# A change to a kernel

A Trainium2 kernel in raw Bass. Each change is traced through the code before it is run; then its result is given, and at the end why.

## The inputs

From the reference program:

~~~python
D_MODEL = 1024
BATCH = 1
SEQ = 256
DEPTH = 1
CHUNK = 64
Q_BLOCK = 128
RET_HEADS = 4
RET_HEAD_DIM = 128
RET_WIDTH = RET_HEADS * RET_HEAD_DIM
FOX_HEADS = 8
FOX_HEAD_DIM = 64
FOX_WIDTH = FOX_HEADS * FOX_HEAD_DIM
MIX_WIDTH = RET_WIDTH + FOX_WIDTH
IN_PROJ_WIDTH = 4 * RET_WIDTH + 3 * FOX_WIDTH + FOX_HEADS
ROPE_BASE = 10000.0
N_EXPERTS = 32
TOP_K = 4
D_FF = D_MODEL
SWIGLU_ALPHA = 1.702
SWIGLU_LIMIT = 7.0
EXPERT_BLOCK = 256
RMS_EPS = 1e-5
GN_EPS = 1e-5
kernel_name = "hybrid_retention_fox_moe_block"
_drawn_inputs = setup_inputs
def setup_inputs(seed: int = 0) -> dict:
    key = jax.random.key(seed)
    ks = jax.random.split(key, 14)
    f32 = jnp.float32
    x = jax.random.normal(ks[0], (BATCH, SEQ, D_MODEL), f32)
    norm_mix_g = 1.0 + 0.02 * jax.random.normal(ks[1], (DEPTH, D_MODEL), f32)
    w_in = jax.random.normal(ks[2], (DEPTH, D_MODEL, IN_PROJ_WIDTH), f32) * D_MODEL ** -0.5
    b_forget = jax.random.uniform(ks[3], (DEPTH, FOX_HEADS), f32, minval=1.0, maxval=6.0)
    w_out = jax.random.normal(ks[4], (DEPTH, MIX_WIDTH, D_MODEL), f32) * MIX_WIDTH ** -0.5
    norm_ffn_g = 1.0 + 0.02 * jax.random.normal(ks[5], (DEPTH, D_MODEL), f32)
    w_router = jax.random.normal(ks[6], (DEPTH, D_MODEL, N_EXPERTS), f32) * D_MODEL ** -0.5
    b_router = 0.01 * jax.random.normal(ks[7], (DEPTH, N_EXPERTS), f32)
    w_exp_in = jax.random.normal(ks[8], (DEPTH, N_EXPERTS, D_MODEL, 2 * D_FF), f32) * D_MODEL ** -0.5
    b_exp_in = 0.01 * jax.random.normal(ks[9], (DEPTH, N_EXPERTS, 2 * D_FF), f32)
    w_exp_out = jax.random.normal(ks[10], (DEPTH, N_EXPERTS, D_FF, D_MODEL), f32) * D_FF ** -0.5
    b_exp_out = 0.01 * jax.random.normal(ks[11], (DEPTH, N_EXPERTS, D_MODEL), f32)
    norm_final_g = 1.0 + 0.02 * jax.random.normal(ks[12], (D_MODEL,), f32)
    return {"x": x, "norm_mix_g": norm_mix_g, "w_in": w_in, "b_forget": b_forget,
            "w_out": w_out, "norm_ffn_g": norm_ffn_g, "w_router": w_router,
            "b_router": b_router, "w_exp_in": w_exp_in, "b_exp_in": b_exp_in,
            "w_exp_out": w_exp_out, "b_exp_out": b_exp_out, "norm_final_g": norm_final_g}
def setup_inputs(seed=0):
    import zlib
    import numpy as np
    out = dict(_drawn_inputs(seed))
    spreads = {}
    factors = {'b_exp_in': 8.0, 'b_exp_out': 8.0, 'norm_final_g': 2.886}
    for name, (base, spread) in spreads.items():
        noise = np.random.default_rng([zlib.crc32(name.encode()), seed]).standard_normal(out[name].shape)
        drawn = base * np.exp(spread * noise) if base else spread * noise
        out[name] = __import__('jax').numpy.asarray(drawn.astype(out[name].dtype))
    for name, factor in factors.items():
        out[name] = (out[name] * factor).astype(out[name].dtype)
    return out
~~~

## The kernel

This version passes the check below. Parts that the changes do not touch are left out, as marked.

~~~python
from contextlib import ExitStack
import numpy as np
import concourse.bass as bass
from concourse import mybir
F32 = mybir.dt.float32
BF16 = mybir.dt.bfloat16
I32 = mybir.dt.int32
U32 = mybir.dt.uint32
ALU = mybir.AluOpType
ACT = mybir.ActivationFunctionType
AX = mybir.AxisListType
P = 128
SEQ, DM = 256, 1024
TT = SEQ // P
KC = DM // P
NW = 512
RET_HEADS, RET_D = 4, 128
FOX_HEADS, FOX_D = 8, 64
CHUNK = 64
EXPERTS, TOP_K = 32, 4
SLOTS = 64
ROUNDS = SEQ // SLOTS
UNPICKED = 1024.0
RMS_EPS = GN_EPS = 1e-5
LIMIT, ALPHA = 7.0, 1.702
MASKED = -1e30
CONST_COLS = [("ident", P), ("before", P), ("ones", P), ("causal", P), ("cos", TT * 64),
              ("sin", TT * 64), ("negsin", TT * 64), ("decay", RET_HEADS * 384),
              ("slot_ids", 4 * SLOTS), ("expert_ids", EXPERTS), ("piece_row", EXPERTS + 2)]
CONST_AT = {}
_n = 0
for _name, _w in CONST_COLS:
    CONST_AT[_name] = (_n, _w)
    _n += _w
CONST_W = _n
def constant_table():
    t = np.zeros((P, CONST_W), np.float32)
    def put(name, a):
        at, w = CONST_AT[name]
        t[:a.shape[0], at:at + w] = a.reshape(a.shape[0], w)
# ... lines 41 to 54 left out
    for key0, query0, at, n in ((0, 0, 0, SEQ), (P, P, SEQ, P)):
# ... lines 56 to 65 left out
    rows = np.zeros((P, EXPERTS + 2), np.float32)
    rows[:3 * EXPERTS, :EXPERTS] = np.tile(np.eye(EXPERTS), (3, 1))
    put("piece_row", rows)
    return t
GROUPS = (
    [("gT", "act"), ("uT0", "act"), ("uT1", "dve"), ("uT2", "act"), ("uT3", "dve")]
    + [("fq0", "act"), ("fq1", "act"), ("fz", "dve"), ("fk0", "act"), ("fk1", "act")]
# ... lines 73 to 80 left out
    + [(f"rs{h}", "dve") for h in range(RET_HEADS)]
    + [("rg0", "act"), ("rg1", "act"), ("pv0", "act"), ("pv1", "act")]
    + [("ro0", "dve"), ("ro1", "dve"), ("rT0", "act"), ("rT1", "act")]
    + [(f"out{g}", "dve") for g in range(4)]
    + [("vT00", "act"), ("vT01", "act"), ("logits0", "dve")]
    + [("vT10", "act"), ("vT11", "dve"), ("logits1", "dve"), ("pos", "dve")]
)
GROUP_AT = {name: n for n, (name, _) in enumerate(GROUPS)}
BANKS = 8
QK_GROUPS = [(0, 0, 4, P), (0, 4, 4, P)] + [(1, 2 * j, 2, SEQ) for j in range(4)]
PT_GROUPS = [(0, 0, 0), (0, 0, 4), (1, 0, 0), (1, 0, 4), (1, 1, 0), (1, 1, 4)]
CHUNKS = [("fq", 2048, 0), ("fk", 2560, 1), ("rq", 0, 2), ("rk", 512, 3),
          ("fv", 3072, 0), ("rv", 1024, 1), ("rg", 1536, 2)]
FZ_COL = 3584
SLOT_OF = {name: s for name, _, s in CHUNKS}
OUT_ORDER = [4, 5, 6, 7, 0, 1, 2, 3]
ARENA = {
# ... lines 98 to 104 left out
    "rot": (18432, 1024), "rsc": (18432, 1536),
    "g_ffn": (0, 1024), "g_final": (1024, 1024),
    "bias": (8192, 3072), "bias_rest": (2048, 3072), "bias_rows": (11264, 1536), "bias_part": (12800, 1536),
    "u": (5120, 2048), "u_rest": (2048, 2048), "u_parts": (16384, 3072), "vT": (14336, 2048),
    "xT": (8192, 512), "gm": (8704, 512), "lc": (9216, 512), "lg": (9728, 512), "sg": (10240, 512),
    "act": (10752, 512), "actT": (4096, 512), "cab": (4608, 512), "gs": (7168, 512), "y": (7680, 512),
    "onehot": (12800, 256), "gated": (13056, 256), "result": (5120, 2048),
}
ARENA_W = 19968
ROOT_COLS = [slice(0, 2), slice(2, 6), slice(6, 10), slice(10, 11), slice(11, 12), slice(12, 14)]
RING_W2 = KC * 2 * DM
RING_W = RING_W2 + KC * DM
def build(nc, x, norm_mix_g, w_in, b_forget, w_out, norm_ffn_g, w_router, b_router,
          w_exp_in, b_exp_in, w_exp_out, b_exp_out, norm_final_g, table, out):
    with ExitStack() as ctx:
        def sb(name, shape, dt=F32):
            return ctx.enter_context(nc.sbuf_tensor(name, shape, dt))
        def sem(name):
            return ctx.enter_context(nc.semaphore(name))
        ring = sb("ring", [P, RING_W])
        arena = sb("arena", [P, ARENA_W])
        const = sb("const", [P, CONST_W])
        acc = sb("acc", [P, TT, DM])
        mixT = sb("mixT", [P, KC, SEQ])
        w_z = sb("w_z", [P, KC, FOX_HEADS])
        g_rows = sb("g_rows", [KC, P])
        g_mix = sb("g_mix", [P, KC])
        ident_h = sb("ident_h", [P, P], BF16)
        before_h = sb("before_h", [P, P], BF16)
        ones_h = sb("ones_h", [P, P], BF16)
        causal_h = sb("causal_h", [P, P], BF16)
        b_fox = sb("b_fox", [FOX_HEADS, 1])
        w_rt = sb("w_rt", [P, KC, EXPERTS])
        b_rt = sb("b_rt", [P, EXPERTS])
        ss = sb("ss", [P, 2 * TT])
# ... lines 140 to 145 left out
        inv_root = sb("inv_root", [P, 14])
        root_t = sb("root_t", [P, 14])
        root_sqrt = sb("root_sqrt", [P, 14])
        logits = sb("logits", [P, TT, EXPERTS])
        top_v = sb("top_v", [P, TT, 8])
        top_i = sb("top_i", [P, TT, 8], U32)
        gate4 = sb("gate4", [P, TT, TOP_K])
# ... lines 153 to 158 left out
        most = sb("most", [1, 1], I32)
        sel = sb("sel", [P, TT, SLOTS], BF16)
        sel_row = sb("sel_row", [3 * EXPERTS, SLOTS], BF16)
        psum = ctx.enter_context(nc.psum_tensor("psum", [P, BANKS, NW], F32))
        def area(name, *shape):
            at, w = ARENA[name]
            v = arena[:, at:at + w]
            if len(shape) == 2:
                v = v.rearrange("p (a b) -> p a b", a=shape[0])
            if len(shape) == 3:
                v = v.rearrange("p (a b c) -> p a b c", a=shape[0], b=shape[1])
            return v
        def c(name):
            at, w = CONST_AT[name]
            return const[:, at:at + w]
        ident, before, ones, causal = c("ident"), c("before"), c("ones"), c("causal")
        cos, sin, negsin = (c(n).rearrange("p (t j) -> p t j", t=TT) for n in ("cos", "sin", "negsin"))
        decay = c("decay").rearrange("p (h j) -> p h j", h=RET_HEADS)
        slot_ids, expert_ids, piece_row = c("slot_ids"), c("expert_ids"), c("piece_row")
        uT = area("uT", KC, SEQ)
        xn = area("xn", TT, DM)
        fq, fk, fv = (area(n, TT, NW) for n in ("fq", "fk", "fv"))
        rq, rk, rv, rg, eg, on = (area(n, TT, NW) for n in ("rq", "rk", "rv", "rg", "eg", "on"))
# ... lines 182 to 188 left out
        onehot, gated = (area(n).rearrange("p (t j e) -> p t j e", t=TT, j=TOP_K) for n in ("onehot", "gated"))
        p_w, pT_w = area("p"), area("pT")
        pT0 = pT_w[:, 0:2048].rearrange("p (h t) -> p h t", h=FOX_HEADS)
        pT1 = pT_w[:, 2048:3072].rearrange("p (h t) -> p h t", h=FOX_HEADS)
        vT = area("vT", KC, SEQ)
        u = area("u", TT, DM)
        u_rest = area("u_rest", TT, DM)
        u_parts = area("u_parts").bitcast(BF16).rearrange("p (s t d) -> p s t d", s=3, t=TT)
        bias, bias_rest = area("bias"), area("bias_rest")
        bias_rows, bias_part = area("bias_rows").bitcast(BF16), area("bias_part").bitcast(BF16)
# ... lines 199 to 202 left out
        result = area("result", TT, DM)
        w1 = ring[:, 0:RING_W2].rearrange("p (k n) -> p k n", k=KC)
        w2 = ring[:, RING_W2:].rearrange("p (k n) -> p k n", k=KC)
        def chunk_ap(name):
            s = SLOT_OF[name]
            return ring[:, s * KC * NW:(s + 1) * KC * NW].rearrange("p (k n) -> p k n", k=KC)
        x_in, const_in, tables_in, gain_in, small_in = ([sem(f"x_in{t}") for t in range(TT)], sem("const_in"),
                                                        sem("tables_in"), sem("gain_in"), sem("small_in"))
# ... lines 211 to 214 left out
        psum_full = sem("psum_full")
        freed = {"act": sem("freed_by_act"), "dve": sem("freed_by_dve")}
        dve_done, act_done = sem("dve_done"), sem("act_done")
        xn_ready, aug_zero, gate_f, neg_f = sem("xn_ready"), sem("aug_zero"), sem("gate_f"), sem("neg_f")
        z_abs, z_ln = sem("z_abs"), sem("z_ln")
        max_ready, p_ready, p_norm = sem("max_ready"), sem("p_ready"), sem("p_norm")
        fkz = sem("fkz")
        ron_ready, h_done, sq_done = sem("ron_ready"), sem("h_done"), sem("sq_done")
        u_ready, rows_ready, pool_done = sem("u_ready"), sem("rows_ready"), sem("pool_done")
        topv_ready, gexp_ready, picked_ready, routed = (
            sem("topv_ready"), sem("gexp_ready"), sem("picked_ready"), sem("routed"))
        w1_in = [sem(f"w1_in{k}") for k in range(KC)]
# ... lines 227 to 232 left out
        aT_done, actT_ready, gs_ready, cT_done, cab_ready = (
            sem("aT_done"), sem("actT_ready"), sem("gs_ready"), sem("cT_done"), sem("cab_ready"))
        y_done, y_ready, comb_done, comb_added = sem("y_done"), sem("y_ready"), sem("comb_done"), sem("comb_added")
        root_ready, seed_ready = sem("root_ready"), sem("seed_ready")
        moved, stored, round_stored = sem("moved"), sem("stored"), sem("round_stored")
        final_sq, final_w, final_seed, final_step, final_ready = (
            sem("final_sq"), sem("final_w"), sem("final_seed"), sem("final_step"), sem("final_ready"))
        x_dram = x[0].rearrange("(t p) d -> p t d", p=P)
        out_dram = out[0].rearrange("(t p) d -> p t d", p=P)
        w_in_dram = w_in[0].rearrange("(k p) n -> p k n", p=P)
        w_out_dram = w_out[0].rearrange("(k p) n -> p k n", p=P)
        def bank(name):
            return psum[:, GROUP_AT[name] % BANKS, :]
        def drained(name):
            n = GROUP_AT[name]
            return sum(1 for _, e in GROUPS[:n + 1] if e == GROUPS[n][1])
        def full(name):
            return GROUP_AT[name] + 1
        def free_bank(eng, name):
            n = GROUP_AT[name] - BANKS
            if n >= 0:
                before_name, reader = GROUPS[n]
                eng.wait_ge(freed[reader], drained(before_name))
        Y = GROUP_AT["pos"] % BANKS
        H0, CB = [b for b in range(0, BANKS, 2) if Y not in (b, b + 1)][:2]
        H1 = H0 + 1
        XT, CT, AT = [b for b in range(BANKS) if b not in (Y, H0, H1, CB, CB + 1)]
        block = ctx.enter_context(nc.Block())
        def rounds(eng, body):
            need = eng.alloc_register(f"need_{eng.engine.name}")
            eng.reg_mov(need, SLOTS)
            with eng.Fori(0, ROUNDS) as r:
                with eng.If(eng.snap(need) > r * SLOTS):
                    body(r)
                    eng.wait_ge(routed, 1)
                    eng.reg_load(need, most[0:1, 0:1])
        @block.sync
        def _(sp):
            def load_chunk(name):
                col = {n: cc for n, cc, _ in CHUNKS}[name]
                sp.dma_start(chunk_ap(name), w_in_dram[:, :, col:col + NW]).then_inc(chunk_in[name], 16)
            for t in range(TT):
                sp.dma_start(acc[:, t, :], x_dram[:, t, :]).then_inc(x_in[t], 16)
            for name in ("fq", "fk", "rq", "rk"):
                load_chunk(name)
            for j in range(2):
                k0 = OUT_ORDER[4 * j]
                sp.dma_start(w2[:, 4 * j:4 * j + 4, :], w_out_dram[:, k0:k0 + 4, :]).then_inc(wout_in[j], 16)
            for name, gone in (("fv", "fq1"), ("rv", "fk1"), ("rg", "rq1")):
                sp.wait_ge(psum_full, full(gone))
                load_chunk(name)
            def one_round(r):
                with sp.Fori(0, EXPERTS) as e:
                    i = r * EXPERTS + e
                    for k in range(KC):
                        sp.wait_ge(w1_used, KC * i + k + 1)
                        sp.dma_start(w1[:, k, :], w_exp_in[0, e, k * P:(k + 1) * P, :]).then_inc(w1_in[k], 16)
                    for k in range(KC):
                        if k < KC - 1:
                            sp.wait_ge(w2_used, (KC - 1) * i + k + 1)
                        else:
                            sp.wait_ge(psum_full, full("out3"))
                            sp.wait_ge(y_done, i + 1)
                        sp.dma_start(w2[:, k, :], w_exp_out[0, e, k * P:(k + 1) * P, :]).then_inc(w2_in[k], 16)
                for t in range(TT):
                    sp.wait_ge(final_ready, TT * r + t + 1)
                    sp.dma_start(out_dram[:, t, :], result[:, t, :]).then_inc(stored, 16)
                sp.wait_ge(stored, 16 * TT * r + 16 * TT)
                sp.sem_inc(round_stored, 1)
            rounds(sp, one_round)
        @block.gpsimd
        def _(pool):
# ... lines 305 to 332 left out
            pool.wait_ge(pool_done, 2)
            nc.gpsimd.memset(y, 0.0).then_inc(pool_done, 1)
            pool.wait_ge(pool_done, 3)
            nc.gpsimd.tensor_copy(bias_rows[0:EXPERTS, :], bias_part[0:EXPERTS, :]).then_inc(pool_done, 1)
            pool.wait_ge(pool_done, 4)
            nc.gpsimd.tensor_copy(bias_part[0:n, :], bias_rest[0:n, :]).then_inc(pool_done, 1)
            pool.wait_ge(pool_done, 5)
            nc.gpsimd.tensor_copy(bias_rows[EXPERTS:2 * EXPERTS, :], bias_part[EXPERTS:2 * EXPERTS, :]).then_inc(rows_ready, 1)
            nc.gpsimd.tensor_tensor(bias_rows[2 * EXPERTS:n, :], bias_rest[2 * EXPERTS:n, :],
                                    bias_part[2 * EXPERTS:n, :], ALU.subtract).then_inc(rows_ready, 1)
        @block.tensor
        def _(pe):
# ... lines 345 to 347 left out
            def transposes(name, pieces):
                for j, piece in enumerate(pieces):
                    ins = nc.tensor.transpose(bank(name)[:, j * P:(j + 1) * P], piece, ident)
                ins.then_inc(psum_full, 1)
            def project(name):
                pe.wait_ge(chunk_in[name], 16)
                for t in range(TT):
                    free_bank(pe, f"{name}{t}")
                    for k in range(KC):
                        ins = mm(bank(f"{name}{t}"), uT[:, k, t * P:(t + 1) * P], chunk_ap(name)[:, k, :],
                                 start=(k == 0), stop=(k == KC - 1))
                    ins.then_inc(psum_full, 1)
            pe.wait_ge(const_in, 16)
            pe.wait_ge(gain_in, 16)
            nc.tensor.transpose(bank("gT")[:, 0:KC], g_rows[:, :], ident[0:KC, 0:KC]).then_inc(psum_full, 1)
            pe.wait_ge(xn_ready, TT)
            for g in range(4):
                transposes(f"uT{g}", [xn[:, t, k * P:(k + 1) * P] for k in (2 * g, 2 * g + 1) for t in range(TT)])
# ... lines 366 to 453 left out
            def out_chunk(j, t):
                for n in range(2):
                    ins = mm(bank(f"out{2 * t + n}"), mixT[:, OUT_ORDER[j], t * P:(t + 1) * P],
                             w2[:, j, n * NW:(n + 1) * NW], start=(j == 0), stop=(j == KC - 1))
                    if j == KC - 1:
                        ins.then_inc(psum_full, 1)
                return ins
# ... lines 461 to 472 left out
            pe.wait_ge(wout_in[1], 16)
            for j in range(4, KC):
                out_chunk(j, 0)
            for j in range(4, KC):
                ins = out_chunk(j, 1)
                if j < KC - 1:
                    ins.then_inc(w2_used, 1)
            for t in range(TT):
                pe.wait_ge(u_ready, t + 1)
                for g in range(2):
                    free_bank(pe, f"vT{t}{g}")
                    transposes(f"vT{t}{g}", [u[:, t, k * P:(k + 1) * P] for k in range(4 * g, 4 * g + 4)])
                free_bank(pe, f"logits{t}")
                for k in range(KC):
                    if k % 4 == 0:
                        name = f"vT{t}{k // 4}"
                        pe.wait_ge(freed[GROUPS[GROUP_AT[name]][1]], drained(name))
                    ins = mm(bank(f"logits{t}")[:, 0:EXPERTS], vT[:, k, t * P:(t + 1) * P],
                             w_rt[:, k, :], start=(k == 0), stop=(k == KC - 1))
                ins.then_inc(psum_full, 1)
            pe.wait_ge(halves_ready, 4)
            pe.wait_ge(picked_ready, 2)
            free_bank(pe, "pos")
# ... lines 496 to 501 left out
            def gather():
                for k in range(KC):
                    n = 0
                    for s in range(3):
                        for t in range(TT):
                            ins = mm(psum[:, XT, k * SLOTS:(k + 1) * SLOTS], u_parts[:, s, t, k * P:(k + 1) * P],
                                     sel[:, t, :], start=(n == 0), stop=(n == 5))
                            n += 1
                ins.then_inc(gath_done, 1)
            def combine(t):
                for half in range(2):
                    ins = mm(psum[:, CB + half, :], cab[:, 2 * half + t, :], y, start=True, stop=True)
                ins.then_inc(comb_done, 1)
            def one_round(r):
                g0 = r * (EXPERTS + 1)
                pe.wait_ge(sel_ready, g0 + 1)
                gather()
                pe.wait_ge(routed, 1)
                pe.wait_ge(rows_ready, 2)
                with pe.Fori(0, EXPERTS) as e:
                    i = r * EXPERTS + e
                    g = r * (EXPERTS + 1) + e
# ... lines 524 to 576 left out
                combine(0)
                pe.wait_ge(comb_added, 2 * (g0 + EXPERTS) + 2)
                combine(1)
            rounds(pe, one_round)
        @block.scalar
        def _(eng):
            eng.sem_inc(y_ready, 1)
            eng.dma_start(g_rows[:, :], norm_mix_g[0].rearrange("(k p) -> k p", p=P)).then_inc(gain_in, 16)
            eng.dma_start(const[:, 0:4 * P], table[:, 0:4 * P]).then_inc(const_in, 16)
            eng.dma_start(w_z[:, :, :], w_in_dram[:, :, FZ_COL:FZ_COL + FOX_HEADS]).then_inc(small_in, 16)
            with nc.allow_non_contiguous_dma(reason="eight words"):
# ... lines 588 to 592 left out
            def copy(o, i, scale=1.0):
                return act_i(o, i, ACT.Copy, scale=scale)
            eng.wait_ge(x_in[0], 16)
            act_i(xn[:, 0, :], acc[:, 0, :], ACT.Square, accum_out=ss[:, 0:1]).then_inc(sq_done, 1)
            def square_roots(event):
                cols = ROOT_COLS[event]
                eng.wait_ge(root_ready, event + 1)
                act_i(root_sqrt[:, cols], root_of[:, cols], ACT.Sqrt).then_inc(seed_ready, 1)
            square_roots(0)
            def scaled_uT(name, g):
                eng.wait_ge(psum_full, full(name))
                for j in range(2):
                    k = 2 * g + j
                    ins = copy(uT[:, k, :], bank(name)[:, j * SEQ:(j + 1) * SEQ], scale=g_mix[:, k:k + 1])
                ins.then_inc(freed["act"], 1)
            def read(name, o, i, scale=1.0):
                eng.wait_ge(psum_full, full(name))
                copy(o, i, scale).then_inc(freed["act"], 1)
            def four(name):
                return bank(name).rearrange("p (j t) -> p j t", j=4)
            eng.wait_ge(psum_full, full("gT"))
            copy(g_mix[:, :], bank("gT")[:, 0:KC]).then_inc(freed["act"], 1)
            eng.wait_ge(freed["act"], drained("gT"))
            scaled_uT("uT0", 0)
            scaled_uT("uT2", 2)
# ... lines 618 to 645 left out
            def read_pT(g):
                t, s, h0 = PT_GROUPS[g]
                dst = pT1[:, h0:h0 + 4, :] if s else pT0[:, h0:h0 + 4, t * P:(t + 1) * P]
                read(f"pT{g}", dst, four(f"pT{g}"))
# ... lines 650 to 658 left out
                square_roots(1 + t)
            for t in range(TT):
                read(f"rT{t}", mixT[:, 0:RET_HEADS, t * P:(t + 1) * P], four(f"rT{t}"))
            for t in range(TT):
                eng.wait_ge(h_done, t + 1)
                act_i(area("u", TT, DM)[:, t, :], acc[:, t, :], ACT.Square,
                      accum_out=ss[:, TT + t:TT + t + 1]).then_inc(sq_done, 1)
                square_roots(3 + t)
            for name in ("vT00", "vT01", "vT10"):
                t, g = int(name[2]), int(name[3])
                read(name, vT[:, 4 * g:4 * g + 4, t * P:(t + 1) * P], four(name))
            for t in range(TT):
                eng.wait_ge(topv_ready, t + 1)
                act_i(gate4[:, t, :], top_v[:, t, 0:TOP_K], ACT.Exp, bias=negtop[:, t:t + 1],
                      accum_out=gsum[:, t:t + 1]).then_inc(gexp_ready, 1)
            def read_xT():
                copy(xT[:, :, :], psum[:, XT, :].rearrange("p (k s) -> p k s", k=KC)).then_inc(xT_ready, 1)
# ... lines 676 to 699 left out
        def _(dve):
# ... lines 701 to 704 left out
            def then(ins):
                steps[0] += 1
                ins.then_inc(dve_done, 1)
                dve.wait_ge(dve_done, steps[0])
            def inverse_roots(event, square, scale, eps):
                cols = ROOT_COLS[event]
                w, r, t = root_of[:, cols], inv_root[:, cols], root_t[:, cols]
                if event:
                    dve.wait_ge(root_ready, event)
                v.tensor_scalar(w, square, scale, eps, ALU.mult, ALU.add).then_inc(root_ready, 1)
                dve.wait_ge(seed_ready, event + 1)
                then(v.reciprocal(r, root_sqrt[:, cols]))
                then(v.tensor_tensor(t, r, r, ALU.mult))
                then(v.tensor_tensor(t, t, w, ALU.mult))
                then(v.tensor_scalar(t, t, -0.5, 1.5, ALU.mult, ALU.add))
                then(v.tensor_tensor(r, r, t, ALU.mult))
# ... lines 721 to 730 left out
            for name, g in (("uT1", 1), ("uT3", 3)):
                dve.wait_ge(psum_full, full(name))
                for j in range(2):
                    k = 2 * g + j
                    ins = v.tensor_scalar(uT[:, k, :], bank(name)[:, j * SEQ:(j + 1) * SEQ], g_mix[:, k:k + 1],
                                          None, ALU.mult)
                ins.then_inc(freed["dve"], 1)
            zb, zneg, zlog, zls, zf, znf = (zwork[0:FOX_HEADS, j, :] for j in (0, 1, 3, 4, 5, 6))
            dve.wait_ge(small_in, 16 * 4)
            dve.wait_ge(psum_full, full("fz"))
            v.tensor_scalar(zb, bank("fz")[0:FOX_HEADS, 0:SEQ], b_fox[:, 0:1], None, ALU.add).then_inc(freed["dve"], 1)
            dve.wait_ge(freed["dve"], drained("fz"))
            v.scalar_tensor_tensor(out=zneg, in0=zb, scalar=-1.0, in1=zb, op0=ALU.mult, op1=ALU.min).then_inc(z_abs, 1)
# ... lines 744 to 754 left out
            def four(name):
                return bank(name).rearrange("p (j t) -> p j t", j=4)
            def read(name, o, i):
                dve.wait_ge(psum_full, full(name))
                v.tensor_copy(o, i).then_inc(freed["dve"], 1)
# ... lines 760 to 819 left out
                ins.then_inc(freed["dve"], 1)
                dve.wait_ge(freed["dve"], drained(f"ro{t}"))
                v.tensor_tensor(on[:, t, :], on[:, t, :], rg[:, t, :], ALU.mult).then_inc(ron_ready, 1)
            uf, rest = area("u", TT, DM), area("u_rest", TT, DM)
            def add_mix(t):
                for n in range(2):
                    g = 2 * t + n
                    dve.wait_ge(psum_full, full(f"out{g}"))
                    cols = slice(n * NW, (n + 1) * NW)
                    v.tensor_tensor(acc[:, t, cols], acc[:, t, cols], bank(f"out{g}"), ALU.add).then_inc(freed["dve"], 1)
                dve.wait_ge(freed["dve"], drained(f"out{2 * t + 1}"))
                dve.sem_inc(h_done, 1)
            def norm_h(t):
                dve.wait_ge(sq_done, 2 + t)
                inverse_roots(3 + t, ss[:, TT + t:TT + t + 1], 1.0 / DM, RMS_EPS)
                v.scalar_tensor_tensor(out=u[:, t, :], in0=acc[:, t, :], scalar=inv_root[:, ROOT_COLS[3 + t]],
                                       in1=area("g_ffn"), op0=ALU.mult, op1=ALU.mult).then_inc(u_ready, 1)
                dve.wait_ge(u_ready, t + 1)
            def split_u(t, n):
                left = uf[:, t, :] if n == 0 else rest[:, t, :]
                then(v.tensor_copy(u_parts[:, n, t, :], left))
                out_ = rest[:, t, :] if n == 0 else u_parts[:, 2, t, :]
                then(v.tensor_tensor(out_, left, u_parts[:, n, t, :], ALU.subtract))
            def pick(t):
                name = f"logits{t}"
                dve.wait_ge(psum_full, full(name))
                v.tensor_tensor(logits[:, t, :], bank(name)[:, 0:EXPERTS], b_rt[:, :], ALU.add).then_inc(freed["dve"], 1)
                dve.wait_ge(freed["dve"], drained(name))
                then(v.max(top_v[:, t, :], logits[:, t, :]))
                then(v.max_index(top_i[:, t, :], top_v[:, t, :], logits[:, t, :]))
                shape = [P, TOP_K, EXPERTS]
                then(v.tensor_tensor(onehot[:, t, :, :], expert_ids.rearrange("p (a e) -> p a e", a=1).to_broadcast(shape),
                                     top_i[:, t, 0:TOP_K].rearrange("p (j a) -> p j a", a=1).to_broadcast(shape),
                                     ALU.is_equal))
                v.tensor_reduce(picked[:, t, :], onehot[:, t, :, :].rearrange("p j e -> p e j"), AX.X, ALU.max) \
                    .then_inc(picked_ready, 1)
                v.tensor_scalar(negtop[:, t:t + 1], top_v[:, t, 0:1], -1.0, None, ALU.mult).then_inc(topv_ready, 1)
            dve.wait_ge(gains_in, 32)
            add_mix(0)
            norm_h(0)
            dve.wait_ge(rows_ready, 2)
            split_u(0, 0)
            add_mix(1)
            split_u(0, 1)
            norm_h(1)
            split_u(1, 0)
            pick(0)
            read("vT11", vT[:, 4:8, P:SEQ], four("vT11"))
            split_u(1, 1)
            pick(1)
            dve.wait_ge(picked_ready, TT)
            then(v.tensor_scalar(unpicked[:, :, :], picked[:, :, :], UNPICKED, UNPICKED, ALU.mult, ALU.subtract))
            dve.wait_ge(psum_full, full("pos"))
            pos = bank("pos")
            then(v.tensor_tensor(slot_of[:, :, 0:EXPERTS], pos[:, 0:64].rearrange("p (t e) -> p t e", t=TT),
                                 unpicked[:, :, :], ALU.add))
            def count_and_gates():
                v.tensor_reduce(most[0:1, 0:1], pos[0:1, 64:96], AX.X, ALU.max).then_inc(routed, 1)
                dve.wait_ge(gexp_ready, TT)
                then(v.reciprocal(gsum[:, :], gsum[:, :]))
                shape = [P, TOP_K, EXPERTS]
                for t in range(TT):
                    then(v.tensor_scalar(gate4[:, t, :], gate4[:, t, :], gsum[:, t:t + 1], None, ALU.mult))
                    then(v.tensor_tensor(gated[:, t, :, :], onehot[:, t, :, :],
                                         gate4[:, t, :].rearrange("p (j a) -> p j a", a=1).to_broadcast(shape), ALU.mult))
                    then(v.tensor_reduce(gates[:, t, :], gated[:, t, :, :].rearrange("p j e -> p e j"), AX.X, ALU.add))
            def select(e):
                for t in range(TT):
                    ins = v.tensor_scalar(sel[:, t, :], slot_ids[:, 0:SLOTS], slot_of[:, t, bass.ds(e, 1)], None, ALU.is_equal)
                ins.then_inc(sel_ready, 1)
            def add_combined(t):
                v.tensor_tensor(acc[:, t, :], acc[:, t, :], psum[:, CB:CB + 2, :].rearrange("p b n -> p (b n)"),
                                ALU.add).then_inc(comb_added, 1)
# ... lines 893 to 948 left out
                    v.scalar_tensor_tensor(out=result[:, t, :], in0=acc[:, t, :], scalar=inv_root[:, col:col + 1],
                                           in1=area("g_final"), op0=ALU.mult, op1=ALU.mult).then_inc(final_ready, 1)
            select(0)
            count_and_gates()
            rounds(dve, one_round)
DVE_ROTATED = 16
_INS = ["x", "norm_mix_g", "w_in", "b_forget", "w_out", "norm_ffn_g", "w_router", "b_router",
        "w_exp_in", "b_exp_in", "w_exp_out", "b_exp_out", "norm_final_g"]
def kernel(**inputs):
# ... lines 958 to 964 left out
    for name, a in given:
        arrays[f"in_{name}"] = a
        args.append(nc.dram_tensor(f"in_{name}", a.shape, _mybir.dt.from_np(a.dtype), kind="ExternalInput").ap())
    o = nc.dram_tensor("out_0", (1, SEQ, DM), _mybir.dt.float32, kind="ExternalOutput").ap()
# ... lines 969 to 972 left out
~~~

## The check

Each version is built for the chip and then run in the instruction-level simulator with its race detector on. The run must end, and the outputs must be finite and agree with the reference within bounds. A version can fail by a data race, a semaphore race, a deadlock, NaN or inf, wrong values, a read of memory that it has not written, or a refusal by the build. The simulator fills memory that was never written with NaN and refuses most reads of bytes that still belong to an earlier tile. The race detector takes semaphore waits and drains, with what follows from them, as order. Queue order serves between TensorE's matmuls and transposes, except in the row-tile case below; on another engine it does not order a compute instruction's write after an earlier compute instruction's read, whatever the distance. It also counts as data races, when nothing orders them, two engines on one PSUM bank and 32-partition quadrant, reads included; two matmuls from different row tiles of one tiling mode into one bank and quadrant; and two Pool instructions in which different Q7 cores both read or both write the same 16 partitions, the cores being counted from each operand's start partition. A wait on an engine's compute instruction covers its earlier compute instructions. Most reads of SBUF or PSUM bytes last written under another tensor's name are refused, padding included.

## Change 1, to the kernel above

~~~diff
--- before.py
+++ after.py
@@ -26,7 +26,8 @@
 MASKED = -1e30
 CONST_COLS = [("ident", P), ("before", P), ("ones", P), ("causal", P), ("cos", TT * 64),
               ("sin", TT * 64), ("negsin", TT * 64), ("decay", RET_HEADS * 384),
-              ("slot_ids", 4 * SLOTS), ("expert_ids", EXPERTS), ("piece_row", EXPERTS + 2)]
+              ("slot_ids", 4 * SLOTS), ("expert_ids", EXPERTS), ("piece_row", EXPERTS + 2),
+              ("stack", EXPERTS)]
 CONST_AT = {}
 _n = 0
 for _name, _w in CONST_COLS:
@@ -66,6 +67,7 @@
     rows = np.zeros((P, EXPERTS + 2), np.float32)
     rows[:3 * EXPERTS, :EXPERTS] = np.tile(np.eye(EXPERTS), (3, 1))
     put("piece_row", rows)
+    put("stack", np.tile(np.eye(EXPERTS), (P // EXPERTS, 1)).astype(np.float32))
     return t
 GROUPS = (
     [("gT", "act"), ("uT0", "act"), ("uT1", "dve"), ("uT2", "act"), ("uT3", "dve")]
@@ -81,12 +83,17 @@
     + [(f"rs{h}", "dve") for h in range(RET_HEADS)]
     + [("rg0", "act"), ("rg1", "act"), ("pv0", "act"), ("pv1", "act")]
     + [("ro0", "dve"), ("ro1", "dve"), ("rT0", "act"), ("rT1", "act")]
-    + [(f"out{g}", "dve") for g in range(4)]
-    + [("vT00", "act"), ("vT01", "act"), ("logits0", "dve")]
-    + [("vT10", "act"), ("vT11", "dve"), ("logits1", "dve"), ("pos", "dve")]
+    + [("out0", "dve"), ("out1", "dve"), ("hT00", "act"), ("hT01", "act"), ("part0", "act")]
+    + [("out2", "dve"), ("out3", "dve"), ("logits0", "dve")]
+    + [("hT10", "act"), ("hT11", "dve"), ("part1", "act"), ("logits1", "dve"), ("pos", "dve")]
 )
 GROUP_AT = {name: n for n, (name, _) in enumerate(GROUPS)}
 BANKS = 8
+BANK_OF = {name: n % BANKS for name, n in GROUP_AT.items()}
+_b = BANK_OF["ro0"]
+BANK_OF.update({name: (_b + step) % BANKS for name, step in (
+    ("out0", 4), ("out1", 5), ("out2", 6), ("out3", 7), ("hT00", 0), ("hT01", 1), ("part0", 2), ("logits0", 3),
+    ("hT10", 0), ("hT11", 1), ("part1", 2), ("logits1", 4), ("pos", 6))})
 QK_GROUPS = [(0, 0, 4, P), (0, 4, 4, P)] + [(1, 2 * j, 2, SEQ) for j in range(4)]
 PT_GROUPS = [(0, 0, 0), (0, 0, 4), (1, 0, 0), (1, 0, 4), (1, 1, 0), (1, 1, 4)]
 CHUNKS = [("fq", 2048, 0), ("fk", 2560, 1), ("rq", 0, 2), ("rk", 512, 3),
@@ -105,7 +112,7 @@
     "rot": (18432, 1024), "rsc": (18432, 1536),
     "g_ffn": (0, 1024), "g_final": (1024, 1024),
     "bias": (8192, 3072), "bias_rest": (2048, 3072), "bias_rows": (11264, 1536), "bias_part": (12800, 1536),
-    "u": (5120, 2048), "u_rest": (2048, 2048), "u_parts": (16384, 3072), "vT": (14336, 2048),
+    "u": (5120, 2048), "u_rest": (9216, 2048), "u_parts": (16384, 3072), "hT": (14336, 2048),
     "xT": (8192, 512), "gm": (8704, 512), "lc": (9216, 512), "lg": (9728, 512), "sg": (10240, 512),
     "act": (10752, 512), "actT": (4096, 512), "cab": (4608, 512), "gs": (7168, 512), "y": (7680, 512),
     "onehot": (12800, 256), "gated": (13056, 256), "result": (5120, 2048),
@@ -127,8 +134,8 @@
         acc = sb("acc", [P, TT, DM])
         mixT = sb("mixT", [P, KC, SEQ])
         w_z = sb("w_z", [P, KC, FOX_HEADS])
-        g_rows = sb("g_rows", [KC, P])
-        g_mix = sb("g_mix", [P, KC])
+        g_rows = sb("g_rows", [2 * KC, P])
+        g_cols = sb("g_cols", [P, 2 * KC])
         ident_h = sb("ident_h", [P, P], BF16)
         before_h = sb("before_h", [P, P], BF16)
         ones_h = sb("ones_h", [P, P], BF16)
@@ -146,6 +153,7 @@
         inv_root = sb("inv_root", [P, 14])
         root_t = sb("root_t", [P, 14])
         root_sqrt = sb("root_sqrt", [P, 14])
+        partial = sb("partial", [P, TT, P])
         logits = sb("logits", [P, TT, EXPERTS])
         top_v = sb("top_v", [P, TT, 8])
         top_i = sb("top_i", [P, TT, 8], U32)
@@ -174,7 +182,7 @@
         ident, before, ones, causal = c("ident"), c("before"), c("ones"), c("causal")
         cos, sin, negsin = (c(n).rearrange("p (t j) -> p t j", t=TT) for n in ("cos", "sin", "negsin"))
         decay = c("decay").rearrange("p (h j) -> p h j", h=RET_HEADS)
-        slot_ids, expert_ids, piece_row = c("slot_ids"), c("expert_ids"), c("piece_row")
+        slot_ids, expert_ids, piece_row, stack = c("slot_ids"), c("expert_ids"), c("piece_row"), c("stack")
         uT = area("uT", KC, SEQ)
         xn = area("xn", TT, DM)
         fq, fk, fv = (area(n, TT, NW) for n in ("fq", "fk", "fv"))
@@ -190,7 +198,7 @@
         p_w, pT_w = area("p"), area("pT")
         pT0 = pT_w[:, 0:2048].rearrange("p (h t) -> p h t", h=FOX_HEADS)
         pT1 = pT_w[:, 2048:3072].rearrange("p (h t) -> p h t", h=FOX_HEADS)
-        vT = area("vT", KC, SEQ)
+        hT = area("hT", KC, SEQ)
         u = area("u", TT, DM)
         u_rest = area("u_rest", TT, DM)
         u_parts = area("u_parts").bitcast(BF16).rearrange("p (s t d) -> p s t d", s=3, t=TT)
@@ -220,6 +228,7 @@
         max_ready, p_ready, p_norm = sem("max_ready"), sem("p_ready"), sem("p_norm")
         fkz = sem("fkz")
         ron_ready, h_done, sq_done = sem("ron_ready"), sem("h_done"), sem("sq_done")
+        rest_ready, parts_ready, split_done = sem("rest_ready"), sem("parts_ready"), sem("split_done")
         u_ready, rows_ready, pool_done = sem("u_ready"), sem("rows_ready"), sem("pool_done")
         topv_ready, gexp_ready, picked_ready, routed = (
             sem("topv_ready"), sem("gexp_ready"), sem("picked_ready"), sem("routed"))
@@ -233,7 +242,9 @@
         aT_done, actT_ready, gs_ready, cT_done, cab_ready = (
             sem("aT_done"), sem("actT_ready"), sem("gs_ready"), sem("cT_done"), sem("cab_ready"))
         y_done, y_ready, comb_done, comb_added = sem("y_done"), sem("y_ready"), sem("comb_done"), sem("comb_added")
+        w_rt_ready = sem("w_rt_ready")
         root_ready, seed_ready = sem("root_ready"), sem("seed_ready")
+        row_moved = sem("row_moved")
         moved, stored, round_stored = sem("moved"), sem("stored"), sem("round_stored")
         final_sq, final_w, final_seed, final_step, final_ready = (
             sem("final_sq"), sem("final_w"), sem("final_seed"), sem("final_step"), sem("final_ready"))
@@ -242,18 +253,18 @@
         w_in_dram = w_in[0].rearrange("(k p) n -> p k n", p=P)
         w_out_dram = w_out[0].rearrange("(k p) n -> p k n", p=P)
         def bank(name):
-            return psum[:, GROUP_AT[name] % BANKS, :]
+            return psum[:, BANK_OF[name], :]
         def drained(name):
             n = GROUP_AT[name]
             return sum(1 for _, e in GROUPS[:n + 1] if e == GROUPS[n][1])
         def full(name):
             return GROUP_AT[name] + 1
         def free_bank(eng, name):
-            n = GROUP_AT[name] - BANKS
-            if n >= 0:
-                before_name, reader = GROUPS[n]
-                eng.wait_ge(freed[reader], drained(before_name))
-        Y = GROUP_AT["pos"] % BANKS
+            for before_name, reader in reversed(GROUPS[:GROUP_AT[name]]):
+                if BANK_OF[before_name] == BANK_OF[name]:
+                    eng.wait_ge(freed[reader], drained(before_name))
+                    break
+        Y = BANK_OF["pos"]
         H0, CB = [b for b in range(0, BANKS, 2) if Y not in (b, b + 1)][:2]
         H1 = H0 + 1
         XT, CT, AT = [b for b in range(BANKS) if b not in (Y, H0, H1, CB, CB + 1)]
@@ -333,11 +344,11 @@
             pool.wait_ge(pool_done, 2)
             nc.gpsimd.memset(y, 0.0).then_inc(pool_done, 1)
             pool.wait_ge(pool_done, 3)
-            nc.gpsimd.tensor_copy(bias_rows[0:EXPERTS, :], bias_part[0:EXPERTS, :]).then_inc(pool_done, 1)
+            pool.dma_start(bias_rows[0:EXPERTS, :], bias_part[0:EXPERTS, :]).then_inc(row_moved, 16)
+            pool.wait_ge(row_moved, 16)
+            nc.gpsimd.tensor_copy(bias_part[0:n, :], bias_rest[0:n, :]).then_inc(pool_done, 1)
             pool.wait_ge(pool_done, 4)
-            nc.gpsimd.tensor_copy(bias_part[0:n, :], bias_rest[0:n, :]).then_inc(pool_done, 1)
-            pool.wait_ge(pool_done, 5)
-            nc.gpsimd.tensor_copy(bias_rows[EXPERTS:2 * EXPERTS, :], bias_part[EXPERTS:2 * EXPERTS, :]).then_inc(rows_ready, 1)
+            pool.dma_start(bias_rows[EXPERTS:2 * EXPERTS, :], bias_part[EXPERTS:2 * EXPERTS, :]).then_inc(row_moved, 16)
             nc.gpsimd.tensor_tensor(bias_rows[2 * EXPERTS:n, :], bias_rest[2 * EXPERTS:n, :],
                                     bias_part[2 * EXPERTS:n, :], ALU.subtract).then_inc(rows_ready, 1)
         @block.tensor
@@ -358,8 +369,8 @@
                                  start=(k == 0), stop=(k == KC - 1))
                     ins.then_inc(psum_full, 1)
             pe.wait_ge(const_in, 16)
-            pe.wait_ge(gain_in, 16)
-            nc.tensor.transpose(bank("gT")[:, 0:KC], g_rows[:, :], ident[0:KC, 0:KC]).then_inc(psum_full, 1)
+            pe.wait_ge(gain_in, 32)
+            nc.tensor.transpose(bank("gT")[:, 0:2 * KC], g_rows[:, :], ident[0:2 * KC, 0:2 * KC]).then_inc(psum_full, 1)
             pe.wait_ge(xn_ready, TT)
             for g in range(4):
                 transposes(f"uT{g}", [xn[:, t, k * P:(k + 1) * P] for k in (2 * g, 2 * g + 1) for t in range(TT)])
@@ -473,23 +484,39 @@
             pe.wait_ge(wout_in[1], 16)
             for j in range(4, KC):
                 out_chunk(j, 0)
+            def turn_h(t):
+                pe.wait_ge(h_done, t + 1)
+                for g in range(2):
+                    free_bank(pe, f"hT{t}{g}")
+                    transposes(f"hT{t}{g}", [acc[:, t, k * P:(k + 1) * P] for k in range(4 * g, 4 * g + 4)])
+            def part_logits(t):
+                free_bank(pe, f"part{t}")
+                for k in range(KC):
+                    if k % 4 == 0:
+                        name = f"hT{t}{k // 4}"
+                        pe.wait_ge(freed[GROUPS[GROUP_AT[name]][1]], drained(name))
+                    at = (k % 4) * EXPERTS
+                    ins = mm(bank(f"part{t}")[at:at + EXPERTS, 0:P], w_rt[:, k, :], hT[:, k, t * P:(t + 1) * P],
+                             start=(k < 4), stop=(k >= 4), tile_position=(0, at))
+                ins.then_inc(psum_full, 1)
+            def sum_logits(t):
+                pe.wait_ge(freed["act"], drained(f"part{t}"))
+                free_bank(pe, f"logits{t}")
+                mm(bank(f"logits{t}")[:, 0:EXPERTS], partial[:, t, :], stack, start=True, stop=True).then_inc(psum_full, 1)
+            pe.wait_ge(w_rt_ready, 1)
+            pe.wait_ge(tables_in, 16)
             for j in range(4, KC):
                 ins = out_chunk(j, 1)
                 if j < KC - 1:
                     ins.then_inc(w2_used, 1)
-            for t in range(TT):
-                pe.wait_ge(u_ready, t + 1)
-                for g in range(2):
-                    free_bank(pe, f"vT{t}{g}")
-                    transposes(f"vT{t}{g}", [u[:, t, k * P:(k + 1) * P] for k in range(4 * g, 4 * g + 4)])
-                free_bank(pe, f"logits{t}")
-                for k in range(KC):
-                    if k % 4 == 0:
-                        name = f"vT{t}{k // 4}"
-                        pe.wait_ge(freed[GROUPS[GROUP_AT[name]][1]], drained(name))
-                    ins = mm(bank(f"logits{t}")[:, 0:EXPERTS], vT[:, k, t * P:(t + 1) * P],
-                             w_rt[:, k, :], start=(k == 0), stop=(k == KC - 1))
-                ins.then_inc(psum_full, 1)
+                if j == KC - 3:
+                    turn_h(0)
+                if j == KC - 2:
+                    part_logits(0)
+            sum_logits(0)
+            turn_h(1)
+            part_logits(1)
+            sum_logits(1)
             pe.wait_ge(halves_ready, 4)
             pe.wait_ge(picked_ready, 2)
             free_bank(pe, "pos")
@@ -517,7 +544,8 @@
                 pe.wait_ge(sel_ready, g0 + 1)
                 gather()
                 pe.wait_ge(routed, 1)
-                pe.wait_ge(rows_ready, 2)
+                pe.wait_ge(rows_ready, 1)
+                pe.wait_ge(row_moved, 32)
                 with pe.Fori(0, EXPERTS) as e:
                     i = r * EXPERTS + e
                     g = r * (EXPERTS + 1) + e
@@ -577,11 +605,14 @@
                 combine(0)
                 pe.wait_ge(comb_added, 2 * (g0 + EXPERTS) + 2)
                 combine(1)
+            pe.wait_ge(parts_ready, 3)
+            pe.wait_ge(split_done, TT)
             rounds(pe, one_round)
         @block.scalar
         def _(eng):
             eng.sem_inc(y_ready, 1)
-            eng.dma_start(g_rows[:, :], norm_mix_g[0].rearrange("(k p) -> k p", p=P)).then_inc(gain_in, 16)
+            for j, gain in enumerate((norm_mix_g, norm_ffn_g)):
+                eng.dma_start(g_rows[j * KC:(j + 1) * KC, :], gain[0].rearrange("(k p) -> k p", p=P)).then_inc(gain_in, 16)
             eng.dma_start(const[:, 0:4 * P], table[:, 0:4 * P]).then_inc(const_in, 16)
             eng.dma_start(w_z[:, :, :], w_in_dram[:, :, FZ_COL:FZ_COL + FOX_HEADS]).then_inc(small_in, 16)
             with nc.allow_non_contiguous_dma(reason="eight words"):
@@ -603,7 +634,7 @@
                 eng.wait_ge(psum_full, full(name))
                 for j in range(2):
                     k = 2 * g + j
-                    ins = copy(uT[:, k, :], bank(name)[:, j * SEQ:(j + 1) * SEQ], scale=g_mix[:, k:k + 1])
+                    ins = copy(uT[:, k, :], bank(name)[:, j * SEQ:(j + 1) * SEQ], scale=g_cols[:, k:k + 1])
                 ins.then_inc(freed["act"], 1)
             def read(name, o, i, scale=1.0):
                 eng.wait_ge(psum_full, full(name))
@@ -611,7 +642,7 @@
             def four(name):
                 return bank(name).rearrange("p (j t) -> p j t", j=4)
             eng.wait_ge(psum_full, full("gT"))
-            copy(g_mix[:, :], bank("gT")[:, 0:KC]).then_inc(freed["act"], 1)
+            copy(g_cols[:, :], bank("gT")[:, 0:2 * KC]).then_inc(freed["act"], 1)
             eng.wait_ge(freed["act"], drained("gT"))
             scaled_uT("uT0", 0)
             scaled_uT("uT2", 2)
@@ -659,14 +690,29 @@
                 square_roots(1 + t)
             for t in range(TT):
                 read(f"rT{t}", mixT[:, 0:RET_HEADS, t * P:(t + 1) * P], four(f"rT{t}"))
-            for t in range(TT):
+            def square_h(t):
                 eng.wait_ge(h_done, t + 1)
-                act_i(area("u", TT, DM)[:, t, :], acc[:, t, :], ACT.Square,
-                      accum_out=ss[:, TT + t:TT + t + 1]).then_inc(sq_done, 1)
-                square_roots(3 + t)
-            for name in ("vT00", "vT01", "vT10"):
+                act_i(u[:, t, :], acc[:, t, :], ACT.Square, accum_out=ss[:, TT + t:TT + t + 1]).then_inc(sq_done, 1)
+            def read_hT(name):
                 t, g = int(name[2]), int(name[3])
-                read(name, vT[:, 4 * g:4 * g + 4, t * P:(t + 1) * P], four(name))
+                read(name, hT[:, 4 * g:4 * g + 4, t * P:(t + 1) * P], four(name))
+            def read_part(t):
+                read(f"part{t}", partial[:, t, :], bank(f"part{t}")[:, 0:P])
+            square_h(0)
+            square_roots(3)
+            read_hT("hT00")
+            read_hT("hT01")
+            eng.wait_ge(rest_ready, 1)
+            copy(u_parts[:, 1, 0, :], u_rest[:, 0, :]).then_inc(parts_ready, 1)
+            read_part(0)
+            square_h(1)
+            read_hT("hT10")
+            square_roots(4)
+            read_part(1)
+            eng.wait_ge(u_ready, TT)
+            copy(u_parts[:, 0, 1, :], u[:, 1, :]).then_inc(parts_ready, 1)
+            eng.wait_ge(rest_ready, 2)
+            copy(u_parts[:, 1, 1, :], u_rest[:, 1, :]).then_inc(parts_ready, 1)
             for t in range(TT):
                 eng.wait_ge(topv_ready, t + 1)
                 act_i(gate4[:, t, :], top_v[:, t, 0:TOP_K], ACT.Exp, bias=negtop[:, t:t + 1],
@@ -732,11 +778,14 @@
                 dve.wait_ge(psum_full, full(name))
                 for j in range(2):
                     k = 2 * g + j
-                    ins = v.tensor_scalar(uT[:, k, :], bank(name)[:, j * SEQ:(j + 1) * SEQ], g_mix[:, k:k + 1],
+                    ins = v.tensor_scalar(uT[:, k, :], bank(name)[:, j * SEQ:(j + 1) * SEQ], g_cols[:, k:k + 1],
                                           None, ALU.mult)
                 ins.then_inc(freed["dve"], 1)
             zb, zneg, zlog, zls, zf, znf = (zwork[0:FOX_HEADS, j, :] for j in (0, 1, 3, 4, 5, 6))
             dve.wait_ge(small_in, 16 * 4)
+            v.tensor_tensor(w_rt[:, :, :], w_rt[:, :, :],
+                            g_cols[:, KC:2 * KC].rearrange("p (k a) -> p k a", a=1).to_broadcast([P, KC, EXPERTS]),
+                            ALU.mult).then_inc(w_rt_ready, 1)
             dve.wait_ge(psum_full, full("fz"))
             v.tensor_scalar(zb, bank("fz")[0:FOX_HEADS, 0:SEQ], b_fox[:, 0:1], None, ALU.add).then_inc(freed["dve"], 1)
             dve.wait_ge(freed["dve"], drained("fz"))
@@ -820,7 +869,6 @@
                 ins.then_inc(freed["dve"], 1)
                 dve.wait_ge(freed["dve"], drained(f"ro{t}"))
                 v.tensor_tensor(on[:, t, :], on[:, t, :], rg[:, t, :], ALU.mult).then_inc(ron_ready, 1)
-            uf, rest = area("u", TT, DM), area("u_rest", TT, DM)
             def add_mix(t):
                 for n in range(2):
                     g = 2 * t + n
@@ -829,21 +877,25 @@
                     v.tensor_tensor(acc[:, t, cols], acc[:, t, cols], bank(f"out{g}"), ALU.add).then_inc(freed["dve"], 1)
                 dve.wait_ge(freed["dve"], drained(f"out{2 * t + 1}"))
                 dve.sem_inc(h_done, 1)
-            def norm_h(t):
+            def h_roots(t):
                 dve.wait_ge(sq_done, 2 + t)
                 inverse_roots(3 + t, ss[:, TT + t:TT + t + 1], 1.0 / DM, RMS_EPS)
+            def norm_h(t):
                 v.scalar_tensor_tensor(out=u[:, t, :], in0=acc[:, t, :], scalar=inv_root[:, ROOT_COLS[3 + t]],
                                        in1=area("g_ffn"), op0=ALU.mult, op1=ALU.mult).then_inc(u_ready, 1)
                 dve.wait_ge(u_ready, t + 1)
-            def split_u(t, n):
-                left = uf[:, t, :] if n == 0 else rest[:, t, :]
-                then(v.tensor_copy(u_parts[:, n, t, :], left))
-                out_ = rest[:, t, :] if n == 0 else u_parts[:, 2, t, :]
-                then(v.tensor_tensor(out_, left, u_parts[:, n, t, :], ALU.subtract))
+            def u_less_part0(t):
+                v.tensor_tensor(u_rest[:, t, :], u[:, t, :], u_parts[:, 0, t, :], ALU.subtract).then_inc(rest_ready, 1)
+                dve.wait_ge(rest_ready, t + 1)
+            def last_part(t):
+                v.tensor_tensor(u_parts[:, 2, t, :], u_rest[:, t, :], u_parts[:, 1, t, :], ALU.subtract) \
+                    .then_inc(split_done, 1)
             def pick(t):
                 name = f"logits{t}"
                 dve.wait_ge(psum_full, full(name))
-                v.tensor_tensor(logits[:, t, :], bank(name)[:, 0:EXPERTS], b_rt[:, :], ALU.add).then_inc(freed["dve"], 1)
+                v.scalar_tensor_tensor(out=logits[:, t, :], in0=bank(name)[:, 0:EXPERTS],
+                                       scalar=inv_root[:, ROOT_COLS[3 + t]], in1=b_rt[:, :],
+                                       op0=ALU.mult, op1=ALU.add).then_inc(freed["dve"], 1)
                 dve.wait_ge(freed["dve"], drained(name))
                 then(v.max(top_v[:, t, :], logits[:, t, :]))
                 then(v.max_index(top_i[:, t, :], top_v[:, t, :], logits[:, t, :]))
@@ -856,25 +908,24 @@
                 v.tensor_scalar(negtop[:, t:t + 1], top_v[:, t, 0:1], -1.0, None, ALU.mult).then_inc(topv_ready, 1)
             dve.wait_ge(gains_in, 32)
             add_mix(0)
+            h_roots(0)
             norm_h(0)
-            dve.wait_ge(rows_ready, 2)
-            split_u(0, 0)
+            then(v.tensor_copy(u_parts[:, 0, 0, :], u[:, 0, :]))
+            dve.wait_ge(pool_done, 2)
+            u_less_part0(0)
             add_mix(1)
-            split_u(0, 1)
+            pick(0)
+            read("hT11", hT[:, 4:8, P:SEQ], four("hT11"))
+            h_roots(1)
+            pick(1)
             norm_h(1)
-            split_u(1, 0)
-            pick(0)
-            read("vT11", vT[:, 4:8, P:SEQ], four("vT11"))
-            split_u(1, 1)
-            pick(1)
             dve.wait_ge(picked_ready, TT)
             then(v.tensor_scalar(unpicked[:, :, :], picked[:, :, :], UNPICKED, UNPICKED, ALU.mult, ALU.subtract))
             dve.wait_ge(psum_full, full("pos"))
             pos = bank("pos")
             then(v.tensor_tensor(slot_of[:, :, 0:EXPERTS], pos[:, 0:64].rearrange("p (t e) -> p t e", t=TT),
                                  unpicked[:, :, :], ALU.add))
-            def count_and_gates():
-                v.tensor_reduce(most[0:1, 0:1], pos[0:1, 64:96], AX.X, ALU.max).then_inc(routed, 1)
+            def gates_by_expert():
                 dve.wait_ge(gexp_ready, TT)
                 then(v.reciprocal(gsum[:, :], gsum[:, :]))
                 shape = [P, TOP_K, EXPERTS]
@@ -949,7 +1000,13 @@
                     v.scalar_tensor_tensor(out=result[:, t, :], in0=acc[:, t, :], scalar=inv_root[:, col:col + 1],
                                            in1=area("g_final"), op0=ALU.mult, op1=ALU.mult).then_inc(final_ready, 1)
             select(0)
-            count_and_gates()
+            v.tensor_reduce(most[0:1, 0:1], pos[0:1, 64:96], AX.X, ALU.max).then_inc(routed, 1)
+            dve.wait_ge(parts_ready, 2)
+            u_less_part0(1)
+            last_part(0)
+            dve.wait_ge(parts_ready, 3)
+            last_part(1)
+            gates_by_expert()
             rounds(dve, one_round)
 DVE_ROTATED = 16
 _INS = ["x", "norm_mix_g", "w_in", "b_forget", "w_out", "norm_ffn_g", "w_router", "b_router",
~~~

### Trace

1. Hunks in diff order.
 - Constants: a `stack` column block, 32 wide, with its fill.
 - `GROUPS`: out2 and out3 move after part0; `vT*` becomes `hT*`; part0 and part1 are added. `BANK_OF` overrides the bank numbers.
 - `ARENA`: `u_rest` moves from 2048 to 9216; `vT` becomes `hT` at 14336.
 - `g_rows` has 16 rows, `g_cols` 16 columns; `partial` is new.
 - Semaphores: `rest_ready`, `parts_ready`, `split_done`, `w_rt_ready`, `row_moved`.
 - `bank`, `free_bank` and `Y` use `BANK_OF`.
 - Pool: two `bias_rows` copies become DMAs on `row_moved`; the `pool_done` numbers shift.
 - PE: the gT transpose is wider; router logits come from transposed `acc` through column tiles and `stack`; `rows_ready` is awaited at 1 and `row_moved` at 32.
 - ACT: two gain DMAs, new read order, three `u_parts` copies.
 - DVE: `w_rt` is scaled by the gain; `pick` scales by the root; the split is reordered. `dve.wait_ge(rows_ready, 2)` is replaced by `dve.wait_ge(pool_done, 2)`.

2. Does the PE's order of `psum_full` increments match `GROUPS`? `out_chunk(j, 0)` ends with out0 and out1. In the second loop j=5 is followed by hT00 and hT01, j=6 by part0, and j=7 increments out2 and out3. Then come logits0, hT10, hT11, part1, logits1, pos. That is the list exactly. The `w2_used` increments stay at j=4, 5, 6 there.

3. Do the readers match? ACT frees hT00, hT01, part0, hT10, part1. DVE frees out0 to out3, logits0, hT11, logits1. Both agree with the reader columns, so `drained` counts right.

4. Banks, relative to ro0: out0–3 take 4–7, hT00 0, hT01 1, part0 2, logits0 3, hT10 0, hT11 1, part1 2, logits1 4, pos 6. `free_bank` searches backwards: hT00 finds ro0, part0 rT0, logits0 rT1, part1 part0, logits1 out0, pos out2. out0–3 still find the groups eight before them. Each earlier reader is awaited, and `Y` equals its old bank. The interleaved transposes do not touch open banks 6 and 7.

5. Do the column tiles in part0 clear each other? For k=0..3 the output is partitions 0, 32, 64, 96, 32 rows each, with `start=(k < 4)`; k=4..7 accumulate into the same quadrant. The Trainium skill's PSUM page says that `first_mm` clears only the quadrants written, so the four groups are independent. They are column tiles of one row position over all 128 rows, so no row-tile conflict arises. The ACT read covers 128 written partitions. `partial[:, t, :]` against the stacked identities sums the four pieces to [token, expert]. The definition of `mm` is left out, so how it forwards `tile_position` is not judged.

6. Values: the gain moves into `w_rt` and the root into `pick`, so h times gain times root is the old product. `w_rt_ready` orders the scaling before PE reads, and `tables_in` orders the `stack` load. The w_rt load itself is left out; DVE does wait for `small_in` at 64.

7. Can the new waits form a cycle? `turn_h(0)` needs h_done 1, which needs out0 and out1, already issued. ACT needs root_ready 4 from `h_roots(0)`, then rest_ready 1 from DVE, which needs pool_done 2. part0 is read after that, while DVE `add_mix(1)` needs out3, which PE reaches once hT01 is drained. ACT `square_h(1)` follows h_done 2. parts_ready 3 needs rest_ready 2, which DVE gives after parts_ready 2, and ACT reaches that after u_ready 2. No cycle shows.

8. `u_rest` now spans 9216..11264, inside `bias` (8192..11264). The Pool lines up to pool_done 2 are partly left out, but the printed Pool lines after it read only `bias_part` and `bias_rest`. Waiting for pool_done 2 therefore appears meant to cover the last read of `bias`. On the other side, lc, lg, sg and act reuse these words in the experts; PE waits for parts_ready 3 and split_done 2 before its rounds, which closes that.

9. What else did the removed wait protect? Before, rows_ready 2 was awaited ahead of everything in `pick`, so all Pool work on the bias pieces was complete. Now DVE holds only pool_done 2. `bias_part` is at 12800..14336. `onehot` is at 12800..13056, and `gated` at 13056..13312. Both overlap it.

10. Pool after pool_done 2: memset of `y` (pool_done 3), a DMA reading `bias_part[0:EXPERTS, :]`, a wait for row_moved 16, `tensor_copy(bias_part[0:n, :], bias_rest[0:n, :])` (pool_done 4), a DMA reading partitions 32–63, and a subtract reading from partition 64. All come after the value for which DVE waits. `bias_part` is bf16, 3072 elements in 1536 words, so its first 512 elements per partition are the `onehot` words.

11. DVE `pick(0)` writes `onehot[:, 0, :, :]`: 128 words from 12800 on 128 partitions. Do its other waits order the Pool accesses? `psum_full` at logits0 passes through PE waits for h_done, the freed counts, w_rt_ready and tables_in; PE's rows_ready and row_moved waits stand in `one_round`, after pick. ACT's printed waits here are h_done, root_ready, psum_full and rest_ready. None derives from pool_done 3 or 4, row_moved or rows_ready. The omitted DVE parts precede this code or belong to the rounds. So the `onehot` write is unordered with Pool's write of `bias_part` and with both DMAs' reads. In bytes, both engines touch word 12800 onward on partitions 0–31 at least.

12. The consequence can go both ways: a late Pool copy can overwrite `onehot` before the `picked` reduction, or `onehot` can corrupt the bias pieces. The SBUF→SBUF DMA and its wait must both fit between pool_done 2 and the pick on an unenforced schedule; elapsed time supplies no order. `gated` comes later, again without a rows_ready wait.

13. The Pool change itself: the second DMA starts after pool_done 4, and the next subtract only reads. PE waits for both rows_ready 1 and row_moved 32, so `bias_rows` is complete for the experts.

14. Space: growth is 128 bytes of constants, 32 for `g_cols` and 1024 for `partial`, 1184 per partition. ring 98304, arena 79872, const 11144, acc and mixT 16384 make 205704; the printed small tensors add 4156: w_z 256, g_rows 512, g_cols 64, four bf16 tables 1024, b_fox 4, w_rt 1024, b_rt 128, ss 16, three root tensors 168, partial 1024, logits through gate4 416, and with most, sel and sel_row another 388 less the overlap in rounding. That is near 210.7 thousand against about 212,800. The omitted declarations prevent a total, so a refusal is a residual risk.

15. Ranking: the `onehot`/`bias_part` overlap is a missing order on every schedule, visible in printed lines. Space is only possible. The forecast is a data race, first met around `pick(0)` and Pool's bias pieces.

Verdict before the run: it fails with a data race (chance of passing: 8 in 100).

### Result

The version failed with a data race.

~~~text
RaceCondition: Single-core race (core 0)
WRITE(arena) without proper synchronization with prior op READ(arena) that updates row_moved to 16, but this WRITE only waited on row_moved >= 0. The prior op is SDMA packets on SWDGE queue 0 (qPoolDynamic) engines 0,1,2,3,4,5,6,7,8,9,10,11,12,13,14,15 (#14 on engine 0).
Prior Instruction I-281 :  PL DMACopy wait:S[pool_done]>=3 out=[dt.bfloat16@arena_set+22528:[[39936, 32], [1, 3072]]] in=[dt.bfloat16@arena_set+25600:[[39936, 32], [1, 3072]]] queue=qPoolDynamic mode=Copy oob_is_err=True cce_op=AluOpType.bypass single_packet=False ant_dge_precooked=False  update:S[row_moved]+=16
Current Instruction I-1488 : DVE TensorTensor wait:S[dve_done]>=47 out=[dt.float32@arena_set+12800:[[19968, 128], [1, 128]]] in=[dt.float32@const_set+2688:[[2786, 128], [0, 4], [1, 32]], dt.uint32@top_i_set:[[16, 128], [1, 4], [0, 32]]] op=AluOpType.is_equal  update:S[dve_done]++1
~~~

## Trying a fix

Steps 9 to 12 found this: I-1488 is the `onehot` write at word 12800, I-281 the first `row_moved` DMA, reading `bias_part`. `pick(0)` needs `row_moved` 32 for both DMAs and `rows_ready` 1 for Pool's copy and subtract; this also covers `gated`.

~~~diff
--- before.py
+++ after.py
@@ -915,4 +915,6 @@
             u_less_part0(0)
             add_mix(1)
+            dve.wait_ge(rows_ready, 1)
+            dve.wait_ge(row_moved, 32)
             pick(0)
             read("hT11", hT[:, 4:8, P:SEQ], four("hT11"))
~~~

The two waits put every Pool and DMA access to `bias_part` before the first `onehot` write, and `pick(1)` and `gated` follow on DVE. The printed Pool lines from `pool_done` 2 on wait for nothing from DVE, so no cycle shows, and the counts end at 1 and 32. No space is added. What remains is a second fault behind this one, in the left-out `mm` or in the new read and split order; traced, both look sound. Chance of passing: 82 in 100.

The patched version passed the check.

The run confirms that with `rows_ready` 1 and `row_moved` 32 awaited before `pick(0)` the check passes, a chip run not made. Both waits are needed, as neither covers the other's last work, so the patch cures the fault. It gives up the overlap of both picks with Pool's remaining bias work; `u_less_part0(0)` and `add_mix(1)` keep theirs. Directly before the first `onehot` write inside `pick` would also do, by the code; that was not run.

## Why change 1 failed

The rule, which follows from the check's account of order and from the Trainium skill (a DMA has landed only at its full semaphore count, and engines are unsynchronized), is that a compute instruction's write must be ordered after another engine's or a DMA's earlier reads and writes of the same bytes, by semaphore waits or drains and what follows from them. Before the change `dve.wait_ge(rows_ready, 2)` gave it, ahead of both picks. A chip could be harmed: expert bias pieces could be read as one-hot values, or the Pool copy could overwrite `onehot`. That is not run.

The trace in hindsight. The forecast was right, by the right cause. Steps 9 to 11 decided it: the lost wait, the shared words, the absent chain.
Step 4 is false in "out0–3 still find the groups eight before them": in the new list out2 and out3 find theirs eleven back.
Step 13 is false in "the next subtract only reads": it writes `bias_rows[2 * EXPERTS:n, :]`.
Step 14 is false in "the printed small tensors add 4156": its listed terms give 4636, and 388 more makes 5024, so 210728 in all.
The run reached the simulator, which settles the refusal doubt in step 14. The patched version passed, so the left-out `mm` and the new split order, which the try named as risks, raised nothing in the check. Step 8 rests partly on left-out Pool lines. Step 11 rests on the left-out lines before the picks holding no such wait; the message, which finds that the write waited only on `row_moved >= 0`, bears that out for the DMA.

To carry over. When a wait on the end of another engine's work is replaced by a wait on an earlier stage, list every buffer that the remaining work still reads or writes and compare its address range with each later read or write that the old wait covered; the pair needs an order wherever they overlap and one side writes.
